# A change to a kernel

A Trainium2 kernel in raw Bass. Each change is traced through the code before it is run; then its result is given, and at the end why.

## The inputs

From the reference program:

~~~python
D_MODEL = 1024
BATCH = 1
SEQ = 1024
DEPTH = 1
D_CONV = 512
CONV_K = 3
N_HEADS = 8
HEAD_DIM = 64
D_ATTN = N_HEADS * HEAD_DIM
N_IDX_HEADS = 8
IDX_DIM = 64
TOPK_MAX = 256
Q_BLOCK = 128
N_BUCKETS = 32
MAX_EXACT = 16
MAX_DISTANCE = 128
D_FF = -(-8 * D_MODEL // (3 * 256)) * 256
EPS = 1e-6
PROJ_SIZES = (
    D_CONV, D_CONV, D_CONV,
    D_ATTN, HEAD_DIM, HEAD_DIM,
    N_IDX_HEADS * IDX_DIM, IDX_DIM,
    N_IDX_HEADS,
    D_MODEL, D_MODEL,
)
N_PROJ = int(sum(PROJ_SIZES))
PROJ_SPLITS = [int(v) for v in np.cumsum(PROJ_SIZES)[:-1]]
DEPTH_2 = 2
N_A = DEPTH_2 // 2
N_B = DEPTH_2 - N_A
EXPAND = 2
A_WIDTH = EXPAND * D_MODEL
POOL_WINDOWS = (2, 4, 8, 16)
N_POOL_GROUPS = len(POOL_WINDOWS)
GROUP_WIDTH = A_WIDTH // N_POOL_GROUPS
N_HEADS_2 = D_MODEL // HEAD_DIM
N_KV_HEADS = max(1, N_HEADS_2 // 8)
GQA_GROUPS = N_HEADS_2 // N_KV_HEADS
B_WIDTH = N_HEADS_2 * HEAD_DIM
WINDOW = 128
BLOCK = 128
NEG_INF = -1e30
_drawn_inputs = setup_inputs
def setup_inputs(seed=0):
    out = dict(first_inputs(seed))
    for name, value in second_inputs(seed + 1).items():
        if name != "x":
            out[name + "_2"] = value
    return out
def setup_inputs(seed=0):
    import zlib
    import numpy as np
    out = dict(_drawn_inputs(seed))
    spreads = {}
    factors = {'b_gate': 8.0,
     'g_ffn': 4.18,
     'g_final': 2.687,
     'norm_g_2': 4.14,
     'ada_b_2': 3.817,
     'a_scale_2': 3.036,
     'kv_norm_g_2': 8.0,
     'kv_ada_b_2': 8.0,
     'b_sinks_2': 37.023,
     'rel_bias_2': 3.197}
    for name, (base, spread) in spreads.items():
        noise = np.random.default_rng([zlib.crc32(name.encode()), seed]).standard_normal(out[name].shape)
        drawn = base * np.exp(spread * noise) if base else spread * noise
        out[name] = __import__('jax').numpy.asarray(drawn.astype(out[name].dtype))
    for name, factor in factors.items():
        out[name] = (out[name] * factor).astype(out[name].dtype)
    return out
~~~

## The kernel

This version passes the check below. Parts that the changes do not touch are left out, as marked.

~~~python
from contextlib import ExitStack
import numpy as np
import concourse.bass as bass
from concourse import mybir
F32 = mybir.dt.float32
FR = mybir.dt.float32r
ALU = mybir.AluOpType
ACT = mybir.ActivationFunctionType
AXX = mybir.AxisListType.X
S = 1024
NT = 8
T = 4096
# ... lines 13 to 28 left out
    def up(self, *events):
        self.n += self.step
        for event in events:
            self.table[event] = (self.name, self.n)
        return self.sem
class Ins:
    def then_inc(self, sem, n):
        return self
# ... lines 37 to 39 left out
    def wait_ge(self, signal, n):
        if signal is not None and self.passed.get(signal.name, 0) < n:
            self.e.wait_ge(signal.sem, n)
            self.passed[signal.name] = n
    def matmul(self, *a, **k):
        return self.e.matmul(*a, **k) if self.e else Ins()
    def transpose(self, *a, **k):
        return self.e.transpose(*a, **k) if self.e else Ins()
    def activation(self, *a, **k):
        return self.e.activation(*a, **k) if self.e else Ins()
    def tensor_tensor(self, *a, **k):
        return self.e.tensor_tensor(*a, **k) if self.e else Ins()
    def scalar_tensor_tensor(self, *a, **k):
        return self.e.scalar_tensor_tensor(*a, **k) if self.e else Ins()
    def tensor_scalar(self, *a, **k):
        return self.e.tensor_scalar(*a, **k) if self.e else Ins()
# ... lines 56 to 59 left out
    def memset(self, *a, **k):
        return self.e.memset(*a, **k) if self.e else Ins()
# ... lines 62 to 73 left out
def pipeline(n, stages):
    for s in range(min(lag for lag, _ in stages), n + max(lag for lag, _ in stages)):
        for lag, f in stages:
            if 0 <= s - lag < n:
                f(s - lag)
class Half:
    def __init__(self, ap):
        self.ap, self.before, self.taken = ap, [], 0
class Blocks:
    def __init__(self, name, hi, lo, f32):
        self.name, self.hi, self.lo, self.f32 = name, hi, lo, f32
# ... lines 85 to 91 left out
class Net:
# ... lines 93 to 97 left out
        self.sig = {}
        self.units = self.n_blocks = 0
    def tell(self, name, sem, step=1):
        self.sig[name] = Signal(self.table, name, sem, step)
        return self.sig[name]
    def at(self, *event):
        if self.dry:
            return None, 0
        name, n = self.table[event]
        return self.sig[name], n
    def sb(self, name, tile, cols=S, dt=F32, off=0, parts=128):
        key = (name, tile, dt)
        if key not in self.mem:
            self.mem[key] = self.nc.alloc_sbuf_tensor_at(name, [parts, cols], dt, offset=BASE + tile * T + off)
        return self.mem[key]
# ... lines 113 to 118 left out
    def setup(self):
# ... lines 120 to 124 left out
        self.tmp = [self.sb(f"tmp{i}", 10 + i) for i in range(5)]
        if "ps" not in self.mem:
            self.mem["ps"] = [self.nc.alloc_psum_tensor(f"ps{i}", [128, S], F32) for i in range(4)]
# ... lines 128 to 137 left out
        self.vec = small("vec", V_ALL)
# ... lines 139 to 144 left out
        self.st = small("st", 128)
        self.m8 = small("m8", 32)
        self.sk = small("sk", 16)
# ... lines 148 to 162 left out
        self.KH, self.KL = m("kp0", 24, FR), m("kp2", 26, FR)
# ... lines 164 to 188 left out
        self.G = [(m(f"gh{i}", 32 + i, FR), m(f"gl{i}", 2 + i, FR)) for i in range(4)]
        place = lambda i, d: (m(f"gp{i}", i, FR), m(f"gq{i}", i + d, FR))
        self.GP = ([place(i, 2) for i in (4, 5)] + [place(16 + 8 * (g % 2) + i, 4) for g in range(4) for i in range(4)]
                   + self.G)
        low = [6, 7] + [20 + 8 * (g % 2) + i for g in range(4) for i in range(4)] + [2, 3, 4, 5]
        self.GF = [m(f"gf{i}", i) for i in low]
        self.PO = [(m(f"poh{i}", 8 + i, FR), m(f"pol{i}", 12 + i, FR)) for i in range(4)]
        self.pw = [(m(f"pwa{i}", 8 + i), m(f"pwb{i}", 12 + i)) for i in range(4)]
        gat = [(z + i, y + i) for z, y in ((16, 20), (24, 28), (4, 16), (32, 0)) for i in range(4)]
        self.GA = [(m(f"gah{z}", z, FR), m(f"gal{y}", y, FR)) for z, y in gat]
        self.gz, self.gy = [m(f"gz{z}", z) for z, y in gat], [m(f"gy{y}", y) for z, y in gat]
        self.ada = [m(f"ada{i}", 4 + i) for i in range(2)]
# ... lines 201 to 208 stand in the diff
        otile = [24, 25, 26, 27, 28, 29, 30, 4, 31, 32, 35, 22, 23, 7, 33, 34]
        self.o2h = [m(f"o2h{j}", otile[j], FR) for j in range(8)]
        self.o2l = [m(f"o2l{j}", otile[8 + j], FR) for j in range(8)]
        self.zs = self.sb("zs", 51, 512)
# ... lines 213 to 219 left out
        self.xs = self.dram("xs", [S, S])
# ... lines 221 to 245 left out
    def take(self, e, key, wide=True, ring=None):
        self.takes += 1
        if ring is not None:
            place = [ring.pop(0)]
            ring.extend(place)
        elif wide:
            i = min(self.pool4, key=lambda i: max(h.taken for h in self.halves[2 * i:2 * i + 2]))
            place = self.halves[2 * i:2 * i + 2]
        else:
            place = [min((self.halves[2 * i + h] for i in self.pool4 for h in (0, 1)), key=lambda x: x.taken)]
        for half in place:
            for before in half.before:
                e.wait_ge(*self.at("free", before))
            half.before, half.taken = [key], self.takes
        self.places[key] = place[0].ap if len(place) == 1 else self.mem["ps"][i][:, :]
        return self.places[key]
    def ps(self, key):
        return self.places[key]
# ... lines 264 to 266 left out
        self.po, self.kept = self.halves[2 * i:2 * i + 2], i
# ... lines 268 to 281 left out
    def w8(self, w, c0, n=128, k0=0, nk=8):
        src = w[k0:k0 + nk * 128, c0:c0 + n].rearrange("(k p) n -> p k n", p=128)
        return src, nk, n
    def add_raw(self, name, tile, after=()):
        self.raws.append([(name, self.sb(f"raw{name}", tile)), tuple(after)])
    def add_slot(self, tile, after=()):
# ... lines 288 to 336 left out
        at = {kind: b0 + i for i, kind in enumerate(kinds)}
# ... lines 338 to 381 left out
    def block_sums(self, e, b, signal):
        kind, u, c, n, pair = self.blocks[b]
        u, v, at = pair
        r0, r1 = self.raw_of[u][1], self.raw_of[v][1]
        low, high = slice(0, 512), slice(512, 1024)
        for event in self.slot_free[b]:
# ... lines 388 to 390 left out
        of = self.sum_of(b)
# ... lines 392 to 408 left out
        end, at = self.upto(key, ahead), self.made_by[who]
# ... lines 410 to 431 left out
    def gemm(self, e, key, u, acts, halves=(0, 1), col0=0, m=128, hooks={}, end=True, wide=True):
        _, nk, n = self.plan[u]
        out = self.places[key] if (key, "open") in self.opened else self.take(e, key, wide)
        self.opened.add((key, "open"))
        for k in range(nk):
# ... lines 437 to 440 left out
            hi, lo, ready = acts[k]
# ... lines 442 to 459 left out
    def prods(self, e, o, L, R, first, last):
        for i, (a, b) in enumerate(((L[0], R[0]), (L[0], R[1]), (L[1], R[0]))):
            ins = e.matmul(o, a, b, start=first and i == 0, stop=last and i == 2)
        return ins
    def by_norm(self, nm, hi, lo, p=(0, 0)):
# ... lines 465 to 472 left out
        block, bank = self.SEVEN[name][1:]
# ... lines 474 to 490 left out
        u, at = self.pair(key, w0, w1)
# ... lines 492 to 510 left out
        for event in free:
            e.wait_ge(*self.at(*event))
        e.activation(to, self.ps((key, "a")), ACT.Copy).then_inc(self.sig["evac"].up(("p1", key)), 1)
    def dve_uv(self, e, key, o):
        vec, U, V = self.sig["vec"], o[:, 0:512], o[:, 512:1024]
# ... lines 516 to 521 left out
    def dve_c22(self, e, key, o):
        V = o[:, 512:1024]
# ... lines 524 to 526 left out
    def dve_c12(self, e, key, o, to, free=()):
        e.wait_ge(*self.at("U", key))
        e.wait_ge(*self.at("prod", key, "P3"))
        for event in free:
# ... lines 531 to 533 left out
    def dve_c21(self, e, key, o):
        U = o[:, 0:512]
# ... lines 536 to 538 left out
    def act_square(self, e, nm, j, h, event):
        c = slice(h * 512, h * 512 + 512)
        e.wait_ge(*self.at(*event))
        for a in range(2 if nm.two else 1):
            scale = nm.g1(j) if a else 1.0
# ... lines 544 to 590 left out
    def dve_sums(self, e, nm, h, diagonal=True):
        p, r = self.ps(("sums", nm.name, h)), self.r8s(nm, h)
        vec = self.sig["vec"]
# ... lines 594 to 640 left out
    def dve_scaled(self, e, nm, p, h, g, lo, hi, shift=None, after=()):
# ... lines 642 to 667 left out
    def act_scaled(self, e, nm, p, h, hi, shift=None, after=()):
# ... lines 669 to 690 left out
    def act_square2(self, e, nm, j, h, event, first=()):
        c, i = slice(h * 512, h * 512 + 512), 8 * h + j
        e.wait_ge(*self.at(*event))
        for before in first if i < 4 else [("prod", "sq", nm.name, (i - 4) // 8, (i - 4) % 8)]:
# ... lines 695 to 710 left out
        vec, r = self.sig["vec"], self.r8s(nm, h)
# ... lines 712 to 740 left out
        for event in events:
# ... lines 742 to 746 left out
    def dve_scale(self, e, nm, j, h, g, before=()):
# ... lines 748 to 750 left out
        for event in before:
# ... lines 752 to 759 left out
    def block_low(self, e, B, block, i, src, shift=None):
        e.wait_ge(*self.at("sethi", B.name, block, i))
        done = self.sig["vlo"].up(("setlo", B.name, block, i))
        hi = B.hi[block][i].bitcast(F32)
# ... lines 764 to 776 left out
    def dve_set0(self, e, nm, B, g, shift=lambda j: None, js=range(NT + 1)):
# ... lines 778 to 782 left out
    def act_set0(self, e, nm, B, shift=lambda j: None, js=range(NT)):
# ... lines 784 to 786 left out
    def dve_set1(self, e, nm, B, g, after, hooks={}, shift=None):
        vec = self.sig["vec"]
# ... lines 789 to 791 left out
        for event in after:
# ... lines 793 to 832 left out
    def act_set1(self, e, nm, B, after, hooks={}, shift=None):
        x1 = [nm.X[j][:, 512:1024] for j in range(NT)]
        for event in after:
# ... lines 836 to 846 left out
    def dve_times_norm(self, e, nm, h, g, js=range(NT)):
# ... lines 848 to 853 left out
        A, C, sig = self.A, self.C, self.sig
# ... lines 855 to 932 left out
        e.tensor_copy(self.vec[:, :], self.ps("vec")[:, 0:V_ALL]).then_inc(
            self.sig["vec"].up(("vec",), ("free", "vec")), 1)
# ... lines 935 to 939 left out
    def pe_first_two(self, e, keys, w8s, hi, lo, nm, p, m=(128, 128), rstd=True):
# ... lines 941 to 948 left out
    def pe_index(self, e):
        W = self.A["w_in"][0]
# ... lines 951 to 977 left out
        for event in self.norm1_over():
# ... lines 979 to 986 left out
        for event in after:
# ... lines 988 to 1004 left out
        for event in self.norm1_over():
# ... lines 1006 to 1022 left out
        for event in self.norm1_over():
# ... lines 1024 to 1050 left out
        ps = [self.take(e, key, W > 512) for key in keys]
# ... lines 1052 to 1057 left out
    def act_scores(self, e):
        for b in range(2, NT):
            W = (b + 1) * 128
# ... lines 1061 to 1065 left out
                e.activation(self.tmp[i % 5][:, 0:W], self.ps(("score", b, hd))[:, 0:W], ACT.Relu).then_inc(
                    self.sig["evac"].up(("relu", b, hd), ("free", ("score", b, hd))), 1)
    def dve_scores(self, e):
        vec = self.sig["vec"]
        for b in range(2, NT):
            W = (b + 1) * 128
# ... lines 1072 to 1098 left out
    def pool_scores(self, e):
        gps = self.sig["gps"]
        for event in self.norm1_over():
# ... lines 1102 to 1137 left out
    def pool_conv(self, e):
        gps = self.sig["gps"]
# ... lines 1140 to 1221 left out
        e.activation(self.kt[:, :], self.ps("kv"), ACT.Copy).then_inc(self.sig["evac"].up(("kt1",), ("free", "kv")), 1)
# ... lines 1223 to 1257 left out
    def pe_values_pads(self, e, key, src, src_event):
        p = self.take(e, key)
        e.wait_ge(*self.at(*src_event))
        for i in range(NT):
            ins = e.transpose(p[:, i * 128:i * 128 + 128], src[:, i * 128:i * 128 + 128], self.ident[:, :])
        ins.then_inc(self.sig["prod"].up(("prod", key)), 1)
    def value_pads(self, key, pads, row):
        v = self.ps(key)[:, :].rearrange("p (i c) -> p i c", c=128)[:, :, row:row + 64]
        for n, (H, L, c) in enumerate(((pads[0], pads[1], 0), (pads[2], pads[3], 64))):
            yield n, v, *(x[:, :].rearrange("p (i c) -> p i c", c=128)[:, :, c:c + 64] for x in (H, L))
    def act_value_pads(self, e, key, pads, row, after):
        e.wait_ge(*self.at("prod", key))
        for event in after:
            e.wait_ge(*self.at(*event))
        for n, v, h, l in self.value_pads(key, pads, row):
            e.activation(h, v, ACT.Copy).then_inc(self.sig["ahi"].up(("vhi", key, n)), 1)
    def dve_value_pads(self, e, key, pads, row):
        for n, v, h, l in self.value_pads(key, pads, row):
            e.wait_ge(*self.at("vhi", key, 1))
            marks = [("vlo", key, n)] + ([("free", key)] if n else [])
            e.tensor_tensor(l, v, h.bitcast(F32), ALU.subtract).then_inc(self.sig["vlo"].up(*marks), 1)
    def pool_zero_v(self, e, pads, event, after):
        for x in after:
            e.wait_ge(*self.at(*x))
        for p, h in pads:
            ins = e.memset(p[:, :].rearrange("p (i c) -> p i c", c=128)[:, :, h:h + 64].bitcast(F32), 0.0)
        ins.then_inc(self.sig["gps"].up(event), 1)
    def pe_attend(self, e):
        self.pe_values_pads(e, "v1", self.kt, ("kt1",))
        def score(n):
            b, hd = self.ITEMS1[n]
            if n % 2:
                return
            for event in (("qhi", hd // 2), ("qlo", hd // 2), ("klo", 1, 0), ("klo", 1, 1)):
                e.wait_ge(*self.at(*event))
            self.pe_logits(e, [("s", n), ("s", n + 1)], self.qh[hd // 2], self.ql[hd // 2], b)
        def turn(n):
            b, hd = self.ITEMS1[n]
            p, L = self.take(e, ("p", n), b > 3), self.LA[n % 7]
# ... lines 1297 to 1301 left out
        def values(n, part):
# ... lines 1303 to 1305 left out
            odd = hd % 2
            if not odd and part == 0:
                self.take(e, ("o", n // 4), ring=self.po)
            po = self.ps(("o", n // 4))
            V = (self.VO, self.VLO) if odd else (self.VE, self.VLE)
            PH, PL = self.pt1[odd]
# ... lines 1312 to 1327 left out
    def act_attend(self, e):
        self.act_value_pads(e, "v1", (self.VE, self.VLE, self.VO, self.VLO), 64, [("zv1",)])
        def norm(n):
            if n % 2:
                W, L = (self.ITEMS1[n][0] + 1) * 128, self.LA[n % 7]
# ... lines 1333 to 1335 left out
        def turned(n):
            PH, PL, src = self.turned1(n)
# ... lines 1338 to 1340 left out
        def stored(n):
# ... lines 1342 to 1348 left out
        def exps(n):
            W, L = (self.ITEMS1[n][0] + 1) * 128, self.LA[n % 7]
            mf, mx, sm, rs = self.st1(n)
# ... lines 1352 to 1357 left out
    def turned1(self, n):
        b, hd = self.ITEMS1[n]
        W = (b + 1) * 128
        PH, PL = (p[:, 0:2 * W].rearrange("p (i h c) -> p i h c", h=2, c=128)[:, :, n // 2 % 2, :]
                  for p in self.pt1[n % 2])
        return PH, PL, self.ps(("p", n))[:, 0:W].rearrange("p (i c) -> p i c", c=128)
    def dve_attend(self, e):
        vec = self.sig["vec"]
        self.dve_value_pads(e, "v1", (self.VE, self.VLE, self.VO, self.VLO), 64)
        def norm(n):
            mf, mx, sm, rs = self.st1(n)
            e.wait_ge(*self.at("exp", n))
            e.reciprocal(rs, sm).then_inc(vec.up(("share", n)), 1)
        def top(n):
            b, hd = self.ITEMS1[n]
            W, L, p = (b + 1) * 128, self.LA[n % 7], self.ps(("s", n))
            near = min(W, 256)
            far = W - near
            mf, mx, sm, rs = self.st1(n)
# ... lines 1377 to 1392 left out
        def turned(n):
            PH, PL, src = self.turned1(n)
# ... lines 1395 to 1398 left out
    def pool_attend(self, e):
        self.pool_zero_v(e, ((self.VE, 64), (self.VLE, 64), (self.VO, 0), (self.VLO, 0)), ("zv1",), [self.PROJECTED])
        for n in range(0, 64, 2):
            W, L = (self.ITEMS1[n][0] + 1) * 128, self.LA[n % 7]
# ... lines 1403 to 1442 left out
        for event in self.ATTENDED:
# ... lines 1444 to 1462 left out
        vec = self.sig["vec"]
# ... lines 1464 to 1478 left out
        for event in self.ATTENDED:
# ... lines 1480 to 1514 left out
    def dve_update(self, e, nm, name, h, j, before, gate=None):
# ... lines 1516 to 1518 left out
        for event in before:
# ... lines 1520 to 1522 left out
            e.tensor_tensor(X[:, c], X[:, c], p, ALU.add).then_inc(self.sig["vec"].up(*marks), 1)
# ... lines 1524 to 1528 left out
    def pe_out(self, e):
        acts = self.made(self.mh, self.ml, [[("mhi", j), ("mlo", j)] for j in range(NT)])
        W = self.A["w_out"][0]
# ... lines 1532 to 1554 left out
        for event in self.branch_over():
# ... lines 1556 to 1569 left out
    def pe_down(self, e, name, g, W, rows, tiles, places, hooks={}):
# ... lines 1571 to 1579 left out
    def pe_ffn(self, e):
        A, B = self.A, self.B2
# ... lines 1582 to 1644 left out
        for event in self.down_free(f):
# ... lines 1646 to 1658 left out
    def act_ffn(self, e):
        B = self.B2
# ... lines 1661 to 1717 left out
        B, vec = self.B2, self.sig["vec"]
# ... lines 1719 to 1805 left out
        for event in [("adasum", c - 2)] if c >= 2 else self.set_done(self.B2):
# ... lines 1807 to 1810 left out
        vec = self.sig["vec"]
# ... lines 1812 to 1832 left out
    def pe_join(self, e):
        tiles = self.group(5)
        acts = self.made(*zip(*(self.GP[f] for f in tiles)), [[("ghi", "down", f), ("glo", "down", f)] for f in tiles])
        W = self.A["w_ffn_down"][0]
# ... lines 1837 to 1878 left out
    def pe_pool(self, e):
        A, B = self.A, self.B3
# ... lines 1881 to 1904 left out
    def pe_group(self, e, g):
        W = self.A["a_w_group_2"][0, g]
        us = [self.unit(("y", 4 * g + k), self.w8(W, 128 * k, 256, nk=4)) for k in (0, 2)]
        out = {}
        for part in ((0, 1, 2), (3,)) if g == 3 else ((0, 1, 2, 3),):
            for m in range(4):
                if part[0] == 0:
                    out[m] = self.take(e, ("y", 4 * g + m))
                for k in part:
# ... lines 1914 to 1917 left out
                    hi, lo = self.PO[k]
# ... lines 1919 to 1973 left out
    def act_pool(self, e):
        B, evac, ahi = self.B3, self.sig["evac"], self.sig["ahi"]
# ... lines 1976 to 2029 left out
        for event in self.u_free(t):
# ... lines 2031 to 2054 left out
    def act_gated(self, e, f):
        e.wait_ge(*self.at("gated", f))
        e.activation(self.GA[f][0][:, :], self.gy[f][:, :], ACT.Copy).then_inc(self.sig["ahi"].up(("ghi", "pool", f)), 1)
    def dve_pool(self, e):
        B, vec = self.B3, self.sig["vec"]
# ... lines 2060 to 2109 left out
        for g in range(3):
            for j in range(NT):
# ... lines 2112 to 2120 left out
                e.scalar_tensor_tensor(out=self.X[j][:, :], in0=self.ps(("pool", g, j)), scalar=self.md(16)(j),
                                       in1=self.X[j][:, :], op0=ALU.mult, op1=ALU.add).then_inc(
# ... lines 2123 to 2134 left out
    def dve_windows(self, e, t):
        vec, g, w = self.sig["vec"], t // 4, 2 << t // 4
# ... lines 2137 to 2139 left out
        for event in [("prod", ("y", 4 * g - 1))] if g else self.set_done(self.B3):
# ... lines 2141 to 2153 left out
        e.scalar_tensor_tensor(out=u[:, :], in0=src[:, :], scalar=1.0 / w, in1=u[:, :], op0=ALU.mult,
                               op1=ALU.subtract).then_inc(vec.up(("pooled", t)), 1)
    def dve_pooled(self, e, t):
        H, L = self.PO[t % 4]
        e.wait_ge(*self.at("phi", t))
        e.tensor_tensor(L[:, :], self.uz(t)[1][:, :], H[:, :].bitcast(F32), ALU.subtract).then_inc(
# ... lines 2160 to 2166 left out
    def dve_gated_low(self, e, f):
        e.wait_ge(*self.at("ghi", "pool", f))
        e.tensor_tensor(self.GA[f][1][:, :], self.gy[f][:, :], self.GA[f][0][:, :].bitcast(F32), ALU.subtract).then_inc(
# ... lines 2170 to 2174 left out
    def pe_keys(self, e):
        acts = self.made(*zip(*(self.GA[t] for t in range(12, 16))),
                         [[("ghi", "pool", t), ("glo", "pool", t)] for t in range(12, 16)])
        W = self.A["a_w_out_2"][0]
        self.pe_by_halves(e, "pl", lambda j: self.w8(W, 128 * j, 256, k0=1536, nk=4), acts, 4, 256,
                          {1: lambda: self.pe_sums(e, self.n4, 0), 2: lambda: self.pe_rstd(e, self.n4, 0)})
        self.pe_first_two(e, ("k2", "v2"), [self.w8(self.A["w_kv_2"], 128 * i) for i in range(2)], self.bh, self.bl,
# ... lines 2182 to 2184 left out
                          (2, 3), rstd=False)
        h = self.by_norm(self.n4, self.bh, self.bl, (2, 3))
        for j in range(16):
# ... lines 2188 to 2194 stand in the diff
    POOL_OUT = ("prod", ("pl", 1, 7), 1)
    def sp_keys(self, e):
        self.half_units(e, "pl", 256, self.sp_w)
        self.sp_w(e, "k2")
        self.sp_w(e, "v2")
        e.wait_ge(*self.at("kx", 1))
        e.dma_start(self.kx0[64:128, :], self.kx0[0:64, :]).then_inc(self.sig["kx0"].up(("kxt", 0)), 16)
        e.dma_start(self.kx1[0:64, :], self.kx1[64:128, :]).then_inc(self.sig["kx1"].up(("kxt", 1)), 16)
        self.sp_w(e, ("b", 0))
        self.sp_w(e, ("b", 1))
        for j in range(NT):
            for h in (0, 1):
                e.wait_ge(*self.at("sum", "n4", h, j))
            e.dma_start(self.xs[j * 128:j * 128 + 128, :], self.X[j][:, :]).then_inc(
                self.sig[f"xs{j}"].up(("xs", j)), 16)
        for j in range(16):
            if j == 3:
                e.wait_ge(*self.at("gst"))
# ... lines 2213 to 2215 left out
            if j == 14:
                e.wait_ge(*self.at("t3free", 9))
                e.wait_ge(*self.at("qd", 0))
                e.dma_start(self.tmp[4][:, :], self.qd[0:128, :]).then_inc(self.sig["ld4"].up(("ql2", 0)), 16)
# ... lines 2220 to 2223 left out
            e.dma_start(self.qd[j * 128:j * 128 + 128, :], self.tmp[i % 5][:, :]).then_inc(
# ... lines 2225 to 2227 left out
    def act_keys(self, e):
        for event in self.POOL_TMP:
# ... lines 2230 to 2241 left out
        self.act_scaled(e, self.n4, 2, 0, self.bh, self.md(24), [("prod", "v2", 0)])
        e.wait_ge(*self.at("prod", "k2"))
        e.wait_ge(*self.at(*self.POOL_OUT))
        e.activation(self.kx0[0:64, :], self.ps("k2")[0:64, :], ACT.Copy).then_inc(self.sig["evac"].up(("kx", 0)), 1)
        e.activation(self.kx1[64:128, :], self.ps("k2")[64:128, :], ACT.Copy).then_inc(
            self.sig["evac"].up(("kx", 1), ("free", "k2")), 1)
        e.wait_ge(*self.at("prod", "v2"))
        e.activation(self.vt[:, :], self.ps("v2"), ACT.Copy).then_inc(self.sig["evac"].up(("vt",), ("free", "v2")), 1)
        self.act_w(e, ("b", 0), 4)
        self.act_w(e, ("b", 1), 4)
        self.act_scaled(e, self.n4, 3, 1, self.bh, self.md(24), [("prod", "v2")])
        for j in range(16):
# ... lines 2254 to 2262 stand in the diff
            e.wait_ge(*self.at("prod", ("b", j)))
            if i < 5:
                e.wait_ge(*self.at("nlo", "n4", 3, 1, 6))
# ... lines 2266 to 2269 left out
                e.wait_ge(*self.at("t3free", i - 5))
            done = self.sig["evac"].up(("bcopy", j), ("free", ("b", j)))
            if j < 8:
# ... lines 2273 to 2292 stand in the diff
        self.half_units(e, "pl", 256, None,
                        lambda h, j: self.dve_update(e, self.n4, "pl", h, j, [("px", j, 2)], self.md(16)), {
            1: lambda: self.dve_sums(e, self.n4, 0),
            2: lambda: self.dve_scaled(e, self.n4, 0, 0, self.g3(2), self.bl, self.bh, self.md(48), [self.POOLED])})
        self.dve_sums(e, self.n4, 1)
        self.dve_scaled(e, self.n4, 1, 1, self.g3(2), self.bl, self.bh, self.md(48), [self.POOLED])
        self.dve_scaled(e, self.n4, 2, 0, self.g3(1), self.bl, self.bh, self.md(24), [("prod", "v2", 0)])
# ... lines 2300 to 2310 stand in the diff
        self.half_units(e, "pl", 256, self.pool_w, None,
                        {2: lambda: self.pool_scaled(e, self.n4, 0, 0, self.bl, self.bh)})
        self.pool_w(e, "k2", 4)
        self.pool_w(e, "v2", 4)
# ... lines 2315 to 2319 left out
        for j in range(16):
            if j in (6, 8):
                kv = j // 2 - 3
                name = "t2%d" % kv
                T = self.T2[kv][:, :].rearrange("p (h c) -> p h c", h=8)
                e.wait_ge(*self.at("flipped", name, 1))
                e.affine_select(out=T, in_=T, compare_op=ALU.is_ge, fill=NEG, base=128, pattern=[[0, 8], [-1, 256]],
                                channel_multiplier=1).then_inc(self.sig["gps"].up(("banded", kv)), 1)
                e.wait_ge(*self.at("banded", kv))
# ... lines 2329 to 2336 stand in the diff
    GATED = tuple(("bcopy", j) for j in (14, 15))
# ... lines 2338 to 2361 stand in the diff
            for i in range(8):
                ins = e.transpose(p[:, i * 128:i * 128 + 128], L[:, i * 128:i * 128 + 128], self.ident[:, :])
            ins.then_inc(self.sig["prod"].up(("prod", ("p2", n))), 1)
        def values(n):
            j, hb, odd = self.ITEMS2[n]
# ... lines 2367 to 2387 stand in the diff
            e.wait_ge(*(self.at("z2lo", m - 1) if m else self.at("prod", "v2")))
            e.wait_ge(*self.at("qd", 8 + m // 2))
            e.dma_start(self.zs[:, :], self.qd[1024 + m // 2 * 128:1152 + m // 2 * 128, m % 2 * 512:m % 2 * 512 + 512]).then_inc(
                self.sig["zs"].up(("zs", m)), 16)
        def stored_low(n):
            if n % 2 and n < 31:
                zload(n // 2 + 1)
        def fetch(n):
            j, hb, odd = self.ITEMS2[n]
            if hb or odd:
# ... lines 2398 to 2400 left out
            else:
                e.wait_ge(*self.at("q2hi", j - 1))
                e.wait_ge(*self.at("q2lo", j - 1))
                e.wait_ge(*self.at("qd", j))
                e.dma_start(self.tmp[4][:, :], self.qd[j * 128:j * 128 + 128, :]).then_inc(self.sig["ld4"].up(("ql2", j)), 16)
        pipeline(32, [(5, stored_low), (-5, fetch)])
    def act_window(self, e):
        def begin(n):
            j, hb, odd = self.ITEMS2[n]
            if hb or odd:
                return
            e.wait_ge(*self.at("ql2", j))
            if j == 0:
                e.wait_ge(*self.at(*self.POOL_OUT))
# ... lines 2415 to 2433 stand in the diff
            e.wait_ge(*(self.at("pv2", n - 2) if n >= 2 else self.at(*self.QZ)))
            e.activation(self.pt2[odd][0][:, :], self.ps(("p2", n)), ACT.Copy).then_inc(self.sig["ahi"].up(("p2hi", n)), 1)
        def stored(n):
            j, hb, odd = self.ITEMS2[n]
            if odd:
                e.wait_ge(*self.at(*self.QZ))
# ... lines 2440 to 2452 stand in the diff
            j, hb, odd = self.ITEMS2[n]
            if hb or odd:
                return
            QH, QL = self.qb[j % 2]
            e.wait_ge(*self.at("q2hi", j))
            e.tensor_tensor(QL[:, :], self.tmp[4][:, :], QH[:, :].bitcast(F32), ALU.subtract).then_inc(
                self.sig["vlo"].up(("q2lo", j)), 1)
# ... lines 2460 to 2469 stand in the diff
            else:
# ... lines 2471 to 2485 stand in the diff
            e.reciprocal(rd, sm).then_inc(vec.up(("share2", n)), 1)
        def turned_low(n):
            odd = self.ITEMS2[n][2]
            PH, PL = self.pt2[odd]
            e.wait_ge(*self.at("p2hi", n))
            e.tensor_tensor(PL[:, :], self.ps(("p2", n)), PH[:, :].bitcast(F32), ALU.subtract).then_inc(
                self.sig["vlo"].up(("p2lo", n), ("free", ("p2", n))), 1)
        def stored(n):
            if n % 2:
                e.wait_ge(*self.at("zs", n // 2))
# ... lines 2496 to 2523 stand in the diff
                if n >= 4:
                    e.wait_ge(*self.at("prod", ("p2", n - 4)))
                else:
# ... lines 2527 to 2533 stand in the diff
        acts = [(self.o2h[j], self.o2l[j], [[("z2hi", 2 * j + 1), ("z2lo", 2 * j + 1)]] * 2) for j in range(NT)]
        W = self.A["b_w_out_2"][0]
        turn = lambda i: lambda: self.pe_turn_out(e, i)
        self.pe_by_halves(e, "bo", lambda j: self.w8(W, 128 * j), acts, 8, 128, {
            1: lambda: self.pe_sums(e, self.n5, 0), 2: turn(0), 3: turn(1), 4: turn(2), 5: turn(3)})
# ... lines 2539 to 2542 left out
    def pe_turn_out(self, e, i):
        p = self.take(e, ("out", i))
# ... lines 2545 to 2548 left out
    def sp_final(self, e):
        for event in self.WINDOWED:
            e.wait_ge(*self.at(*event))
        for j in range(NT):
            e.wait_ge(*self.at("xs", j))
            e.dma_start(self.Y[j][:, :], self.xs[j * 128:j * 128 + 128, :]).then_inc(
                self.sig[f"xs{j}"].up(("y", j)), 16)
        e.dma_start(self.gfull[:, :], self.A["final_g_2"].rearrange("(a n) -> a n", a=1).to_broadcast([128, S])).then_inc(
# ... lines 2557 to 2565 left out
    def act_final(self, e):
        for event in self.WINDOWED:
            e.wait_ge(*self.at(*event))
        def row(i):
            if i % 4 == 1:
                e.wait_ge(*self.at("prod", ("out", i)))
                e.wait_ge(*self.at("rstd", "n5", i // 4))
                if i >= 4:
                    e.wait_ge(*self.at("stored", i - 4))
                r = self.r8s(self.n5, i // 4)
                e.activation(self.os[i % 4][:, :], self.ps(("out", i)), ACT.Copy, scale=r[:, i % 4:i % 4 + 1]).then_inc(
# ... lines 2577 to 2581 left out
    def dve_row(self, e, i):
# ... lines 2583 to 2587 left out
        if i >= 4:
            e.wait_ge(*self.at("stored", i - 4))
# ... lines 2590 to 2594 left out
        for event in self.WINDOWED:
# ... lines 2596 to 2611 left out
    def sp(self, e):
# ... lines 2613 to 2627 left out
        for i in range(4, 8):
            e.wait_ge(*self.at("stored", i))
# ... lines 2630 to 2697 left out
def program(nc, A, out, consts):
# ... lines 2699 to 2707 left out
    with ExitStack() as ctx:
# ... lines 2709 to 2716 left out
        def _(e):
            net.sp(Engine(e))
        @block.tensor
        def _(e):
            net.pe(Engine(e))
        @block.scalar
        def _(e):
            net.act(Engine(e))
        @block.vector
        def _(e):
            net.dve(Engine(e))
        @block.gpsimd
        def _(e):
# ... lines 2730 to 2759 left out
~~~

## The check

Each version is built for the chip and then run in the instruction-level simulator with its race detector on. The run must end, and the outputs must be finite and agree with the reference within bounds. A version can fail by a data race, a semaphore race, a deadlock, NaN or inf, wrong values, a read of memory that it has not written, or a refusal by the build. The simulator fills memory that was never written with NaN and refuses most reads of bytes that still belong to an earlier tile.

## Change 1, to the kernel above

~~~diff
--- before.py
+++ after.py
@@ -201,8 +201,10 @@
         self.ada_acc = [m(f"adacc{i}", 6 + i) for i in range(2)]
         self.dg2 = m("dg2", 1)
         self.kx0, self.kx1, self.vt = m("kx0", 4), m("kx1", 33), m("vt", 34)
-        self.KP = [m(f"k2p{i}", 8 + i, FR) for i in range(4)]
-        self.VP = [m(f"v2p{i}", 12 + i, FR) for i in range(4)]
+        self.K2 = [(m(f"k2h{i}", 8 + 2 * i, FR), m(f"k2l{i}", 9 + 2 * i, FR)) for i in range(2)]
+        self.vc = m("v2c", 12, FR, cols=4096)
+        self.vend = self.sb("v2e", 51, 192, FR, 2048)
+        self.nsk = self.sb("nsk", 51, 16, F32, 2816)
         self.T2 = [m(f"t2{i}", 2 * i, cols=2048) for i in range(2)]
         self.pt2 = [(m(f"p2h{i}", 16 + i, FR), m(f"p2l{i}", 18 + i, FR)) for i in range(2)]
         self.qb = [(m(f"q2h{i}", (5, 20)[i], FR), m(f"q2l{i}", (6, 21)[i], FR)) for i in range(2)]
@@ -2188,7 +2190,7 @@
             if j in (6, 8):
                 self.pe_flip(e, "t2%d" % (j // 2 - 3), self.T2[j // 2 - 3])
             if j == 12:
-                self.pe_values_pads(e, ("v2", 0), self.vt, ("vt",))
+                self.pe_values_pads(e, "v2t", self.vt, ("vt",))
             if j >= 2:
                 self.gemm(e, ("b", j), self.unit(("b", j), self.w8(Wb, 128 * j)), h)
     POOLED = ("prod", ("pool", 2, 7))
@@ -2254,9 +2256,16 @@
             if j in (6, 8):
                 self.act_flip(e, "t2%d" % (j // 2 - 3), self.T2[j // 2 - 3])
             if j == 10:
-                self.act_keys2(e, 0, [("zk2",)])
+                for i in range(NT):
+                    e.wait_ge(*self.at("xs", i))
+                for kv in (0, 1):
+                    self.act_keys2(e, kv)
             if j == 12:
-                self.act_value_pads(e, ("v2", 0), (self.VP[0], self.VP[1], self.VP[2], self.VP[3]), 0, [("zv2",)])
+                e.wait_ge(*self.at("zv2"))
+                e.wait_ge(*self.at("prod", "v2t"))
+                for kv in (0, 1):
+                    for hi, of in self.v2_blocks(kv, 0):
+                        e.activation(hi, of(self.ps("v2t")), ACT.Copy).then_inc(self.sig["ahi"].up(("v2hi", kv)), 1)
             if j >= 2:
                 self.act_w(e, ("b", j))
             i = self.b_tmp(j)
@@ -2273,20 +2282,32 @@
                 e.activation(self.tmp[i % 5][:, :], self.ps(("b", j)), ACT.Copy, scale=0.125).then_inc(done, 1)
             else:
                 e.activation(self.tmp[i % 5][:, :], self.ps(("b", j)), ACT.Silu).then_inc(done, 1)
-    def act_keys2(self, e, kv, after):
-        kx = (self.kx0, self.kx1)[kv]
+    def act_keys2(self, e, kv):
         e.wait_ge(*self.at("kxt", kv))
-        for event in after:
-            e.wait_ge(*self.at(*event))
-        for n, (sl, H) in enumerate(((slice(0, 64), self.KP[0]), (slice(64, 128), self.KP[2]))):
-            e.activation(H[sl, :], kx[sl, :], ACT.Copy).then_inc(self.sig["ahi"].up(("k2hi", kv, n)), 1)
+        e.activation(self.K2[kv][0][:, :], (self.kx0, self.kx1)[kv][:, :], ACT.Copy).then_inc(
+            self.sig["ahi"].up(("k2hi", kv)), 1)
     def dve_keys2(self, e, kv):
-        kx = (self.kx0, self.kx1)[kv]
-        for n, (sl, H, L) in enumerate(((slice(0, 64), self.KP[0], self.KP[1]),
-                                        (slice(64, 128), self.KP[2], self.KP[3]))):
-            e.wait_ge(*self.at("k2hi", kv, n))
-            e.tensor_tensor(L[sl, :], kx[sl, :], H[sl, :].bitcast(F32), ALU.subtract).then_inc(
-                self.sig["vlo"].up(("k2lo", kv, n)), 1)
+        e.wait_ge(*self.at("k2hi", kv))
+        e.tensor_tensor(self.K2[kv][1][:, :], (self.kx0, self.kx1)[kv][:, :], self.K2[kv][0][:, :].bitcast(F32),
+                        ALU.subtract).then_inc(self.sig["vlo"].up(("k2lo", kv)), 1)
+    def v2(self, kv, low, blk, odd):
+        m = 16 * kv + 8 * low + blk
+        if m == 31:
+            return self.vend[:, 64 - 64 * odd:192 - 64 * odd]
+        return self.vc[:, 128 * m + 64 - 64 * odd:128 * m + 192 - 64 * odd]
+    def v2_parts(self, kv):
+        rows = lambda p: p.rearrange("p (i c) -> p i c", c=128)
+        c, n = 2048 * kv, 7 if kv else 8
+        yield rows(self.vc[:, c:c + 128 * n])[:, :, 64:128], None
+        if kv:
+            yield self.vc[:, c + 960:c + 1024], None
+    def v2_blocks(self, kv, low):
+        c = 2048 * kv + 1024 * low
+        n = 7 if kv and low else 8
+        rows = lambda p: p.rearrange("p (i c) -> p i c", c=128)
+        yield rows(self.vc[:, c:c + 128 * n])[:, :, 64:128], lambda p: rows(p[:, 0:128 * n])[:, :, 64 * kv:64 * kv + 64]
+        if n == 7:
+            yield self.vend[:, 64:128], lambda p: p[:, 896 + 64 * kv:960 + 64 * kv]
     def dve_keys(self, e):
         for event in self.POOL_TMP:
             e.wait_ge(*self.at(*event))
@@ -2300,11 +2321,15 @@
         self.dve_scaled(e, self.n4, 3, 1, self.g3(1), self.bl, self.bh, self.md(24), [("prod", "v2")])
         for j in range(NT):
             e.wait_ge(*self.at("xs", j))
-        for p, h in ((self.KP[0], 64), (self.KP[1], 64), (self.KP[2], 0), (self.KP[3], 0)):
-            ins = e.memset(p[h:h + 64, :].bitcast(F32), 0.0)
-        ins.then_inc(self.sig["vec"].up(("zk2",)), 1)
-        self.dve_keys2(e, 0)
-        self.dve_value_pads(e, ("v2", 0), (self.VP[0], self.VP[1], self.VP[2], self.VP[3]), 0)
+        e.tensor_scalar(self.nsk[:, :], self.sk[:, :], -1.0, None, ALU.mult).then_inc(self.sig["vec"].up(("nsk",)), 1)
+        for kv in (0, 1):
+            self.dve_keys2(e, kv)
+        e.wait_ge(*self.at("prod", "v2t"))
+        for kv in (0, 1):
+            e.wait_ge(*self.at("v2hi", kv))
+            for (l, of), (hi, _) in zip(self.v2_blocks(kv, 1), self.v2_parts(kv)):
+                ins = e.tensor_tensor(l, of(self.ps("v2t")), hi.bitcast(F32), ALU.subtract)
+            ins.then_inc(self.sig["vlo"].up(("v2lo", kv), *([("free", "v2t")] if kv else [])), 1)
     def pool_keys(self, e):
         for event in self.POOL_TMP:
             e.wait_ge(*self.at(*event))
@@ -2329,8 +2354,11 @@
                 e.affine_select(out=T, in_=T, compare_op=ALU.is_gt, fill=NEG, base=0, pattern=[[0, 8], [1, 256]],
                                 channel_multiplier=-1).then_inc(self.sig["gps"].up(("t2", kv)), 1)
             if j == 10:
-                self.pool_zero_v(e, ((self.VP[0], 64), (self.VP[1], 64), (self.VP[2], 0), (self.VP[3], 0)), ("zv2",),
-                                 [("xs", i) for i in range(NT)])
+                for i in range(NT):
+                    e.wait_ge(*self.at("xs", i))
+                e.wait_ge(*self.at("gst"))
+                e.memset(self.vc[:, :].rearrange("p (i c) -> p i c", c=128)[:, :, 0:64].bitcast(F32), 0.0)
+                e.memset(self.vend[:, :].bitcast(F32), 0.0).then_inc(self.sig["gps"].up(("zv2",)), 1)
             if j >= 2:
                 self.pool_w(e, ("b", j))
     ITEMS2 = [(j, hb, odd) for j in range(8) for hb in range(2) for odd in range(2)]
@@ -2338,24 +2366,26 @@
     QZ = ("prod", ("b", 15))
     def st2(self, n):
         c = (n % 4) * 32
-        return [self.st[:, c + 4 * i:c + 4 * i + 4] for i in range(5)]
+        return [self.st[:, c + 4 * i:c + 4 * i + 4] for i in range(4)]
     def pe_window(self, e):
-        def other_values(n):
-            if n == 16:
-                self.pe_values_pads(e, ("v2", 1), self.vt, ("vt",))
         def score(n):
             j, hb, odd = self.ITEMS2[n]
-            QH, QL = self.qb[j % 2]
-            K = (self.KP[2], self.KP[3]) if odd else (self.KP[0], self.KP[1])
-            p = self.take(e, ("s2", n))
-            for event in (("q2hi", j), ("q2lo", j), ("k2lo", j // 4, odd)):
-                e.wait_ge(*self.at(*event))
+            if odd:
+                return
+            (QH, QL), (KH, KL) = self.qb[j % 2], self.K2[j // 4]
             for i in range(4):
+                if i % 2 == 0:
+                    ps = [self.take(e, ("s2", n + k, i // 2), False) for k in (0, 1)]
+                for event in (("q2hi", j), ("q2lo", j), ("k2lo", j // 4)):
+                    e.wait_ge(*self.at(*event))
                 blk = 4 * hb + i
                 c, k = slice(blk * 128, blk * 128 + 128), slice(max(blk - 1, 0) * 128, blk * 128 + 128)
-                o = i * 256 + (128 if blk == 0 else 0)
-                ins = self.prods(e, p[:, o:i * 256 + 256], (QH[:, c], QL[:, c]), (K[0][:, k], K[1][:, k]), True, True)
-            ins.then_inc(self.sig["prod"].up(("prod", ("s2", n))), 1)
+                o = i % 2 * 256 + (128 if blk == 0 else 0)
+                for t, (q, kk) in enumerate(((QH, KH), (QH, KL), (QL, KH))):
+                    for p, r in zip(ps, (slice(0, 64), slice(64, 128))):
+                        ins = e.matmul(p[:, o:i % 2 * 256 + 256], q[r, c], kk[r, k], start=t == 0, stop=t == 2)
+                if i % 2:
+                    ins.then_inc(self.sig["prod"].up(*(("prod", ("s2", n + k, i // 2)) for k in (0, 1))), 1)
         def turn(n):
             p, L = self.take(e, ("p2", n)), self.tmp[n % 4]
             e.wait_ge(*self.at("soft2", n))
@@ -2367,21 +2397,19 @@
             if not odd:
                 self.take(e, ("o2", n // 2), ring=self.po)
             po = self.ps(("o2", n // 2))
-            V = (self.VP[2], self.VP[3]) if odd else (self.VP[0], self.VP[1])
             PH, PL = self.pt2[odd]
             e.wait_ge(*self.at("p2lo", n))
-            e.wait_ge(*self.at("vlo", ("v2", j // 4), 1))
+            e.wait_ge(*self.at("v2lo", j // 4))
             ks = (0, 2, 1, 3, -1) if hb else (0, 2, 1, 3)
             for k in ks:
                 c0, c1 = max(k, 0) * 128, min(k + 2, 4) * 128
                 p0 = k * 256 + 128 if k >= 0 else 0
-                sv, pc = slice((4 * hb + k) * 128, (4 * hb + k + 1) * 128), slice(p0, p0 + c1 - c0)
-                ins = self.prods(e, po[:, c0:c1], (V[0][:, sv], V[1][:, sv]), (PH[:, pc], PL[:, pc]),
-                                 odd == 0 and k == 0, odd == 1 and k == ks[-1])
+                V, pc = [self.v2(j // 4, low, 4 * hb + k, odd) for low in (0, 1)], slice(p0, p0 + c1 - c0)
+                ins = self.prods(e, po[:, c0:c1], V, (PH[:, pc], PL[:, pc]), odd == 0 and k == 0,
+                                 odd == 1 and k == ks[-1])
             ins.then_inc(self.sig["prod"].up(("pv2", n)), 1)
         self.part_banks()
-        pipeline(32, [(4, other_values), (0, lambda n: score(n) if n != 16 else None), (3, turn), (4, values),
-                      (0, lambda n: score(n) if n == 16 else None)])
+        pipeline(32, [(0, score), (3, turn), (4, values)])
         self.join_banks()
     def sp_window(self, e):
         def zload(m):
@@ -2415,19 +2443,19 @@
             elif j == 1:
                 e.wait_ge(*self.at(*self.QZ))
             else:
-                e.wait_ge(*self.at("prod", ("s2", 4 * j - 5)))
+                e.wait_ge(*self.at("prod", ("s2", 4 * j - 5, 1)))
             e.activation(self.qb[j % 2][0][:, :], self.tmp[4][:, :], ACT.Copy).then_inc(self.sig["ahi"].up(("q2hi", j)), 1)
         def exps(n):
             j, hb, odd = self.ITEMS2[n]
             L = self.tmp[n % 4]
-            mm, nm, sm, es, rd = self.st2(n)
+            mm, sm, es, rd = self.st2(n)
             sk = self.sk[:, 2 * j + odd:2 * j + odd + 1]
             e.wait_ge(*self.at("top2", n))
             for i in range(4):
                 o = i * 256 + (128 if hb == 0 and i == 0 else 0)
-                e.activation(L[:, o:i * 256 + 256], L[:, o:i * 256 + 256], ACT.Exp, bias=nm[:, i:i + 1],
+                e.activation(L[:, o:i * 256 + 256], L[:, o:i * 256 + 256], ACT.Exp, bias=mm[:, i:i + 1], scale=-1.0,
                              accum_out=sm[:, i:i + 1])
-            e.activation(es, nm, ACT.Exp, bias=sk).then_inc(self.sig["evac"].up(("exp2", n)), 1)
+            e.activation(es, mm, ACT.Exp, bias=sk).then_inc(self.sig["evac"].up(("exp2", n)), 1)
         def turned(n):
             odd = self.ITEMS2[n][2]
             e.wait_ge(*self.at("prod", ("p2", n)))
@@ -2440,13 +2468,7 @@
                 e.wait_ge(*self.at("zmul", n // 2))
                 e.activation(self.o2h[j][:, hb * 512:hb * 512 + 512], self.zs[:, :], ACT.Copy).then_inc(
                     self.sig["ahi"].up(("z2hi", n // 2)), 1)
-        def other_keys(n):
-            if n == 16:
-                self.act_keys2(e, 1, [("prod", ("s2", 15))])
-        def other_values(n):
-            if n == 16:
-                self.act_value_pads(e, ("v2", 1), (self.VP[0], self.VP[1], self.VP[2], self.VP[3]), 64, [("pv2", 15)])
-        pipeline(32, [(4, other_values), (0, other_keys), (3, turned), (5, stored), (-2, begin), (0, exps)])
+        pipeline(32, [(3, turned), (5, stored), (-2, begin), (0, exps)])
     def dve_window(self, e):
         vec = self.sig["vec"]
         def begin(n):
@@ -2460,10 +2482,10 @@
         def top(n):
             j, hb, odd = self.ITEMS2[n]
             hl = (2 * j + odd) % 8
-            L, p = self.tmp[n % 4], self.ps(("s2", n))
-            mm, nm, sm, es, rd = self.st2(n)
-            sk = self.sk[:, 2 * j + odd:2 * j + odd + 1]
-            e.wait_ge(*self.at("prod", ("s2", n)))
+            L = self.tmp[n % 4]
+            mm, sm, es, rd = self.st2(n)
+            nsk = self.nsk[:, 2 * j + odd:2 * j + odd + 1]
+            e.wait_ge(*self.at("nsk"))
             e.wait_ge(*self.at("t2", j // 4))
             if n >= 4:
                 e.wait_ge(*self.at("prod", ("p2", n - 4)))
@@ -2471,15 +2493,16 @@
                 e.wait_ge(*self.at("t3free", 16))
                 e.wait_ge(*self.at("t3free", n + 10 if n != 1 else 11))
             for i in range(4):
-                o = i * 256 + (128 if hb == 0 and i == 0 else 0)
+                p = self.ps(("s2", n, i // 2))
+                o = 128 if hb == 0 and i == 0 else 0
+                e.wait_ge(*self.at("prod", ("s2", n, i // 2)))
                 ins = e.tensor_tensor_reduce(
-                    L[:, o:i * 256 + 256], p[:, o:i * 256 + 256],
-                    self.T2[j // 4][:, hl * 256 + o - i * 256:hl * 256 + 256], 1.0, sk, ALU.add, ALU.max, mm[:, i:i + 1])
-            ins.then_inc(vec.up(("most2", n), ("free", ("s2", n))), 1)
-            e.wait_ge(*self.at("most2", n))
-            e.tensor_scalar(nm, mm, -1.0, None, ALU.mult).then_inc(vec.up(("top2", n)), 1)
+                    L[:, i * 256 + o:i * 256 + 256], p[:, i % 2 * 256 + o:i % 2 * 256 + 256],
+                    self.T2[j // 4][:, hl * 256 + o:hl * 256 + 256], -1.0, nsk, ALU.add, ALU.min, mm[:, i:i + 1])
+                if i % 2:
+                    ins.then_inc(vec.up(("free", ("s2", n, i // 2)), *([("top2", n)] if i == 3 else [])), 1)
         def norm(n):
-            mm, nm, sm, es, rd = self.st2(n)
+            mm, sm, es, rd = self.st2(n)
             e.wait_ge(*self.at("exp2", n))
             e.tensor_tensor(sm, sm, es, ALU.add).then_inc(vec.up(("all2", n)), 1)
             e.wait_ge(*self.at("all2", n))
@@ -2496,28 +2519,14 @@
                 e.wait_ge(*self.at("pv2", n))
                 e.tensor_tensor(self.zs[:, :], self.zs[:, :], self.ps(("o2", n // 2)), ALU.mult).then_inc(
                     vec.up(("zmul", n // 2), ("free", ("o2", n // 2))), 1)
-        def stored_low(n):
-            j, hb, odd = self.ITEMS2[n]
-            if odd:
-                hs = slice(hb * 512, hb * 512 + 512)
-                e.wait_ge(*self.at("z2hi", n // 2))
-                e.tensor_tensor(self.o2l[j][:, hs], self.zs[:, :], self.o2h[j][:, hs].bitcast(F32), ALU.subtract).then_inc(
-                    self.sig["vlo"].up(("z2lo", n // 2)), 1)
-        def other_keys(n):
-            if n == 16:
-                self.dve_keys2(e, 1)
-        def other_values(n):
-            if n == 16:
-                self.dve_value_pads(e, ("v2", 1), (self.VP[0], self.VP[1], self.VP[2], self.VP[3]), 64)
-        pipeline(32, [(4, other_values), (0, other_keys), (2, norm), (0, top), (5, stored), (3, turned_low),
-                      (5, stored_low), (-2, begin)])
+        pipeline(32, [(2, norm), (0, top), (5, stored), (3, turned_low), (-2, begin)])
     def pool_window(self, e):
         def norm(n):
             L3 = self.tmp[n % 4][:, :].rearrange("p (b c) -> p b c", b=4)
             e.wait_ge(*self.at("share2", n))
             if n % 4 < 2:
                 e.wait_ge(*self.at("zero2", n))
-            e.tensor_tensor(L3, L3, self.st2(n)[4].unsqueeze(2).to_broadcast([128, 4, 256]), ALU.mult).then_inc(
+            e.tensor_tensor(L3, L3, self.st2(n)[3].unsqueeze(2).to_broadcast([128, 4, 256]), ALU.mult).then_inc(
                 self.sig["gps"].up(("soft2", n)), 1)
         def top(n):
             if self.ITEMS2[n][1] == 0:
@@ -2527,7 +2536,14 @@
                     e.wait_ge(*self.at("t3free", 16))
                     e.wait_ge(*self.at("t3free", n + 10 if n != 1 else 11))
                 e.memset(self.tmp[n % 4][:, 0:128], 0.0).then_inc(self.sig["gps"].up(("zero2", n)), 1)
-        pipeline(32, [(2, norm), (0, top)])
+        def stored_low(n):
+            j, hb, odd = self.ITEMS2[n]
+            if odd:
+                hs = slice(hb * 512, hb * 512 + 512)
+                e.wait_ge(*self.at("z2hi", n // 2))
+                e.tensor_tensor(self.o2l[j][:, hs], self.zs[:, :], self.o2h[j][:, hs].bitcast(F32), ALU.subtract).then_inc(
+                    self.sig["plo"].up(("z2lo", n // 2)), 1)
+        pipeline(32, [(2, norm), (0, top), (5, stored_low)])
     WINDOWED = (("pv2", 31), ("z2lo", 15), ("z2hi", 15), ("soft2", 31), ("p2lo", 31))
     def pe_final(self, e):
         self.pe_turn_out_wait = None
~~~

### Trace

1. The diff in order.
 - Layout: `KP`/`VP` (tiles 8..15) become `K2` (8..11), `vc` (4096 columns from 12), `vend` (tile 51, bytes 2048..2816) and `nsk` (2816..2880).
 - `pe_keys`: key `"v2t"` replaces `("v2", 0)`.
 - `act_keys`: both key heads at j == 10, both value heads at j == 12.
 - `act_keys2`/`dve_keys2`: one full-height copy and one subtract per head.
 - New helpers `v2`, `v2_parts`, `v2_blocks`.
 - `dve_keys`: `nsk`, low keys, low values, `("free", "v2t")`.
 - `pool_keys`: zeroes `vc` and `vend` after `xs` and `gst`.
 - `st2` drops to four columns groups. `score` takes four single halves for an even/odd pair, with 64-row operands.
 - `values` reads `v2`. `begin` waits on `("s2", 4*j-5, 1)`.
 - `exps` and `top` work on negated logits.
 - The second-head reload stages disappear. `stored_low` moves from Vector to Pool, on `plo`.

2. Space. `vc` has 4096*4 = 16384 bytes, four tiles of T = 4096, so 12..15, exactly the old `VP` tiles. `K2` takes 8, 9, 10, 11, the old `KP` tiles. In tile 51 `zs` ends at 2048, `vend` at 2048+768 = 2816, `nsk` at 2880. The new names do not overlap one another. Whether something hidden uses the upper half of tile 51 stands in left-out lines; the new `gst` wait before the `vend` memset may cover such a use.

3. Values layout. Block m has zeros in columns 0:64 and values in 64:128. Even heads read 128m+64..128m+192: values, then the next block's zeros. Odd heads read 128m..128m+128: zeros, then values. For m = 30 even, 3904..4032 ends in block 31's zeros, covered by the 32-block memset. For m = 31, `vend` gives 64:192 or 0:128, values at 64:128 and zeros elsewhere. Is a column read unwritten? `vc` 4032:4096 is never written, but m = 31 goes to `vend`, so it is never read. Closed.

4. `v2_blocks` and `v2_parts`. kv = 0: high 0..1024, low 1024..2048, n = 8. kv = 1 high: 2048..3072, n = 8. kv = 1 low: n = 7 from 3072, plus `vend[:, 64:128]`. The matching high view is 2048+960..2048+1024, block 7's values, and PSUM columns 896+64..1024 are token block 7, head 1. Shapes agree, [128,7,64] and [128,64]. `ahi` is raised once per kv since low = 0 yields one item. The low subtract increments on its last instruction, same engine and in order (the Trainium skill calls the Vector queue strict FIFO). Pool's zeroes precede ACT's writes by `e.wait_ge(*self.at("zv2"))`, and Vector follows through `v2hi`.

5. Keys. `kx0` has rows 0:64 from ACT and 64:128 from the `kxt` DMA; `kx1` the reverse. ACT waits `kxt`, so all 128 rows exist. Both halves hold the same key, so `q[r, c]` with `kk[r, k]` gives the even and odd heads. Could ACT overwrite tiles 8..11 while Vector still uses an old tenant? The old order came through Vector's `zk2`. ACT now waits all eight `xs`, and already in its loop `("nlo", "n4", 3, 1, 6)` for tmp slots below 5, as well as the two flips. The old Pool memset of the neighbouring tiles leaned on `xs` and the flip chain. The tenant itself is in left-out lines; the printed waits show no hole.

6. Score PSUM. Two row tiles write together; must they be in separate banks? `ps` is two `take(..., False)`, each one 512-column half, that is one 2 KiB bank, so the row-tile bank clash in the Trainium skill's PSUM page does not arise. In each bank, i = 0 runs t = 0,1,2 to the end before i = 1 starts; its `start` clears bits over a finished group only. The last matmul carries the increment for both keys, and matmuls complete in program order by the skill's tensor page.

7. Can the takes deadlock? `top(n)` waits `("p2", n-4)`, so `turn(n-4)` must not wait for a half freed by `top(n)`. Suppose the three pairs A, B, C start equal within each pair, after the wide `b` takes.
 - Step 0: s2(0,0) A0, (1,0) A1, (0,1) B0, (1,1) B1.
 - Step 2: (2,0) C0, (3,0) C1, (2,1) A0, (3,1) A1.
 - Step 3: turn 0 on B, needing top 1.
 - Step 4: (4,0) C0, (5,0) C1, (4,1) A0, (5,1) A1; turn 1 on B, needing `turned_low(0)`.
 - Step 5: turn 2 on C, needing the first half of top 5, which needs only p2 1, done in step 4.
 - Step 6: (6,0) A0, (7,0) A1, (6,1) B0, (7,1) B1; turn 3 on C, needing `turned_low(2)`, after top 5.
 - Step 7: turn 4 on A, needing top 7, which needs p2 3, done.
 - Step 8: score 8/9 on B and C, turn 5 on A.
 Four singles always fill whole pairs, so the even step's turn never needs a later top. The rotation then continues to n = 31. Closed.

8. Negated softmax. `tensor_tensor_reduce(..., -1.0, nsk, ALU.add, ALU.min, mm)` stores -(p+T2) and takes its minimum starting from -sink, so mm = -max(logits, sink). ACT computes exp(-1*L + mm), the logit less the maximum; masked entries become a large positive L and give 0. `es` = exp(mm + sk). Correct sign throughout, and `st2(n)[3]` is `rd`, matching the four-name unpack. `top2` rides on i == 3, after all four minima; the dropped `most2` guarded only the removed negation.

9. `nsk` is written by Vector from `sk` in `dve_keys`, earlier than any printed read of `sk`. The load and its wait are in left-out lines. The Vector read in `top` waits `nsk`.

10. Moved `stored_low` on Pool. Pool step n+5 waits `z2hi(n//2)`; ACT needs `zmul`, Vector needs `pv2(n)`, PE step n+4 needs `p2lo(n)` and soft2(n+1), made at Pool step n+3. No cycle. `zload` waits `z2lo` before refilling `zs`, and `WINDOWED` still names `z2lo`. The operands are all SBUF, legal for GpSimd. `plo`'s declaration is left out. Output tiles 4, 33, 34 (`kx0`, `kx1`, `vt`) are last read before the window, `kx1` and `vt` earlier than before.

11. `begin` for j = 2 waits ("s2", 3, 1), the last score reading `qb[0]` of j = 0; for j = 7 it is ("s2", 23, 1), n = 20..23 of j = 5. Correct. `("free", "v2t")` is raised once, at kv = 1, after both heads are read.

12. Weighing. No printed line yields a race, a cycle or an unwritten read. The riskiest new accesses are the split half-bank takes, closed by the trace in step 7, and the reuse of tiles 8..15, closed by the `xs`, `nlo` and `zv2` waits. What stays open is unseen: the upper half of tile 51 under `nsk`, and when `sk` arrives. If one of those fails, a race is the likeliest form. The forecast is a pass.

Verdict before the run: it passes the check (chance of passing: 77 in 100).

### Result

The version failed with a data race.

~~~text
PsumBankConflict: PSUM bank conflict (core 0): DVE READ(ps2) and the earlier Activation READ(ps2) both use PSUM bank 4, partitions 0-31, and nothing orders them: the earlier instruction is Activation instruction #1232 and engine DVE is only synchronized with Activation instructions through #1231.
Prior Instruction I-18638 : ACT Activation out=[dt.float32r@v2c_519_set+2112:[[4096, 128], [128, 8], [1, 64]]] in=[dt.float32@ps2_set+64:[[1024, 128], [128, 8], [1, 64]], 0, 1, 0] func=ActivationFunctionType.Copy  update:S[s_ahi]++1
Current Instruction I-23648 : DVE TensorTensor wait:S[s_ahi]>=255 out=[dt.float32r@v2c_519_set+1088:[[4096, 128], [128, 8], [1, 64]]] in=[dt.float32@ps2_set:[[1024, 128], [128, 8], [1, 64]], dt.float32@v2c_519_set+64:[[4096, 128], [128, 8], [1, 64]]] op=AluOpType.subtract  update:S[s_vlo]++1
~~~

## Trying a fix

The Vector subtract for head 0 (output offset 1088 = 1024 + 64, input `ps2` from 0) reads bank 4 while Activation copy #1232 for head 1 (output offset 2112 = 2048 + 64, input `ps2` + 64) may still read it. Different columns do not help: the Trainium skill's PSUM page counts a collision by bank and quadrant, reads against reads included. `act_keys` copies both heads from `"v2t"` back to back, but the new loop in `dve_keys` starts after `e.wait_ge(*self.at("v2hi", kv))` with kv = 0, so Vector is ordered only through #1231. The old code waited for `("vhi", key, 1)`, its last copy, before either subtract. The repair must hold the first subtract until `("v2hi", 1)`. Waiting once before the loop supplies that; delaying Activation instead would add a cross wait. In the window, `turned_low` waits for the whole `p2hi` copy, and no printed place repeats the slip.

~~~diff
--- before.py
+++ after.py
@@ -2326,6 +2326,6 @@
             self.dve_keys2(e, kv)
         e.wait_ge(*self.at("prod", "v2t"))
+        e.wait_ge(*self.at("v2hi", 1))
         for kv in (0, 1):
-            e.wait_ge(*self.at("v2hi", kv))
             for (l, of), (hi, _) in zip(self.v2_blocks(kv, 1), self.v2_parts(kv)):
                 ins = e.tensor_tensor(l, of(self.ps("v2t")), hi.bitcast(F32), ALU.subtract)
~~~

Both head copies precede `("v2hi", 1)` on Activation, so neither subtract can meet a copy in the banks of `"v2t"`. The copies wait for `zv2` and the transpose, and for nothing that Vector does after this point, so no cycle arises. No count or space changes. The remaining risk is a second fault in the window that this one hid, such as a use of tile 51 or an order lost when `z2lo` moved to Pool. A pass is more likely than not. Chance of passing: 77 in 100.

The patched version passed the check.

The pass confirms that waiting for `("v2hi", 1)` before the loop orders all of Vector's reads of `"v2t"` after both Activation copies, and that no second fault shows in the check; the patched version was not run on a chip. This cures the fault. It gives up only the overlap of head 0's subtract with head 1's copy, the very overlap that collided. The layout of the change stays, and the printed lines show no other place to mend. The claim that the wait closes no cycle rests in part on waits in left-out lines of `act_keys`; for those only the finished run speaks.

## Why change 1 failed

The deciding rule comes from the Trainium skill's PSUM page: two engines may not use one bank and quadrant at once, even for two reads. Before the change, `dve_value_pads` waited `e.wait_ge(*self.at("vhi", key, 1))` ahead of each subtract, and that is the last ACT read of the tile. A run of the failing version on a chip could go wrong: the page measured ScalarE read against VectorE read as `PSUM_COLLISION`, with wrong data, when the accesses overlap.

The trace in hindsight. Step 4 stopped short. Its "Vector follows through `v2hi`" holds for the SBUF dependency (the zeroes, and high part before low part, per kv), but the step did not ask whether the same wait also covered the PSUM source. The two engines' reads of `v2t` were never set side by side. The diff shows the lost guard: the removed call of `dve_value_pads` waited for the last copy even when n was 0.

Step 12's "No printed line yields a race" is false for that reason, and its open points, `nsk` and `sk`, were not where the race lay. Step 11's remark that `("free", "v2t")` comes after both heads are read covers only the tile's next user. Step 7's bank rotation holds; step 6 applied the bank rule only to TensorE's writes.

To carry over. When a wait on "all copies of a PSUM tile done" is split into one wait per part, check that no other engine still reads the same bank and quadrant for a later part. Two reads of disjoint columns conflict too, where nothing orders them.
